# A change to a kernel

A Trainium2 kernel in raw Bass. Each change is traced through the code before it is run; then its result is given, and at the end why.

## The inputs

From the reference program:

~~~python
D_MODEL = 1024
BATCH = 1
SEQ = 512
DEPTH = 1
NSA_HEADS = 8
NSA_KV_GROUPS = 2
NSA_GROUP = NSA_HEADS // NSA_KV_GROUPS
NSA_HEAD_DIM = 64
ROPE_DIM = NSA_HEAD_DIM // 4
ROPE_THETA = 500000.0
CMP_BLOCK = 32
CMP_STRIDE = 16
CMP_HIDDEN = 256
SLC_BLOCK = 64
SLC_TOPK = 16
WINDOW = 512
Q_BLOCK = 128
RET_HEADS = 4
RET_QK_DIM = 128
RET_V_DIM = 256
RET_CHUNK = 128
RET_ROPE_THETA = 10000.0
D_FF = 2816
CONV_WIDTH = 3
EPS = 1e-6
NEG = -1e30
NSA_Q_W = NSA_HEADS * NSA_HEAD_DIM
NSA_KV_W = NSA_KV_GROUPS * NSA_HEAD_DIM
RET_QK_W = RET_HEADS * RET_QK_DIM
RET_V_W = RET_HEADS * RET_V_DIM
IN_SPLITS = (NSA_Q_W, 6 * NSA_KV_W, 3 * NSA_HEADS, RET_QK_W, RET_QK_W, RET_V_W, RET_V_W, 2 * D_MODEL)
IN_PROJ_W = sum(IN_SPLITS)
DEPTH_2 = 2
CHUNK = 64
PLE_DIM = 256
MIX_WIDTH = D_MODEL // 2
POOL_WINDOWS = (2, 4, 8, 16)
POOL_GROUPS = len(POOL_WINDOWS)
POOL_GROUP_DIM = MIX_WIDTH // POOL_GROUPS
ATTN_HEADS = 4
ATTN_HEAD_DIM = MIX_WIDTH // (2 * ATTN_HEADS)
N_BRANCHES = 3
def setup_inputs(seed=0):
    out = dict(first_inputs(seed))
    for name, value in second_inputs(seed + 1).items():
        if name != "x":
            out[name + "_2"] = value
    return out
def setup_inputs(seed=0):
    import zlib
    import numpy as np
    out = dict(_drawn_inputs(seed))
    spreads = {}
    factors = {'cmp_pe_k': 200.0,
     'cmp_pe_v': 8.0,
     'ret_gn_w': 6.121,
     'norm_ffn_w': 2.694,
     'ffn_conv_b': 4.808,
     'lam_k1_2': 5.075,
     'norm_ple_g_2': 3.775}
    for name, (base, spread) in spreads.items():
        noise = np.random.default_rng([zlib.crc32(name.encode()), seed]).standard_normal(out[name].shape)
        drawn = base * np.exp(spread * noise) if base else spread * noise
        out[name] = jnp.asarray(drawn.astype(out[name].dtype))
    for name, factor in factors.items():
        out[name] = (out[name] * factor).astype(out[name].dtype)
    return out
~~~

## The kernel

This version passes the check below. Parts that the changes do not touch are left out, as marked.

~~~python
from contextlib import ExitStack, contextmanager
import numpy as np
import concourse.bass as bass
from concourse import mybir
F32 = mybir.dt.float32
F32R = mybir.dt.float32r
ALU = mybir.AluOpType
ACT = mybir.ActivationFunctionType
AX = mybir.AxisListType
P = 128
S = 512
QT = S // P
# ... lines 13 to 19 left out
HEADS, KVG, DH = 8, 2, 64
CMP_BLOCK, CMP_STRIDE, CMP_HIDDEN = 32, 16, 256
NCMP = (S - CMP_BLOCK) // CMP_STRIDE + 1
ROPE_DIM, ROPE_THETA = DH // 4, 500000.0
RH, RDK, RDV, RET_THETA = 4, 128, 256, 10000.0
# ... lines 25 to 32 left out
CMP_UNITS = 8
RET_UNITS = 8
# ... lines 35 to 38 left out
U_CMP = NSA_UNITS
U_RET = U_CMP + CMP_UNITS
# ... lines 41 to 52 left out
C1_MIX, C1_FFN, C1_FIN, C1_GN = 0, 8, 16, 24
# ... lines 54 to 62 left out
PAR_N = max(C1_N, C2_N)
# ... lines 64 to 69 left out
N_RET, N_LAYER = 85, 308
POOLED = [1, 0, 1, 0]
SWAP_RET = [(i + 16) % 32 for i in range(32)]
class Count:
    def __init__(self, start=0):
        self.base, self.k = start, 0
    def now(self):
        return self.base + self.k
    def due(self, n=1):
        self.k += n
        return self.now()
    def up(self, n=1):
        self.k += n
        return n
@contextmanager
def repeat(eng, n, rises):
    start = [(t.base, t.k) for t, _ in rises]
    with eng.Fori(0, n) as i:
        for (t, rise), (base, k) in zip(rises, start):
            t.base, t.k = base + i * rise + k, 0
        yield i
        for m, (t, rise) in enumerate(rises):
            assert t.k == rise, (f"count {m} of the loop", t.k, rise)
    for (t, rise), (base, k) in zip(rises, start):
        t.base, t.k = base, k + n * rise
def build(nc, stream, xT, tab, decay, rope, par1, par2, pT, out):
    ctx = ExitStack()
    with ctx:
        def sb(name, shape, dt=F32):
            return ctx.enter_context(nc.sbuf_tensor(name, shape, dt))
        def sem(name):
            return ctx.enter_context(nc.semaphore(name))
        bank = [ctx.enter_context(nc.psum_tensor(f"bank{i}", [P, S], F32)) for i in range(2)]
        both = ctx.enter_context(nc.psum_tensor("both", [P, 2 * S], F32))
        bank += [both[:, 0:S], both[:, S:2 * S]]
        bank += [ctx.enter_context(nc.psum_tensor(f"bank{i}", [P, S], F32)) for i in range(4, 8)]
        scores = both[:, :].rearrange("p (e s) -> p e s", e=2)
        b_s0, b_s1, b_cmp, b_o, b_r0, b_r1 = bank[2:8]
# ... lines 108 to 112 left out
        y_hi = sb("y_hi", [P, 12, S], F32R)
        y_lo = sb("y_lo", [P, 12, S], F32R)
        h = sb("h", [P, KD, S])
        m = sb("m", [P, KD, S])
        par = sb("par", [P, PAR_N])
        cst = sb("cst", [P, K_N])
        rstd = sb("rstd", [P, S])
        ssum = sb("ssum", [P, S])
# ... lines 121 to 123 left out
        tile_c = sb("tile_c", [P, S])[:, :]
        prob = sb("prob", [P, 2, S])
        pt = sb("pt", [P, 2, S])
        small = sb("small", [P, 64])
        mix_gain = sb("mix_gain", [P, LAYERS * KD])
        work = sb("work", [P, 9 * S + 288])
# ... lines 130 to 132 left out
        tile_a, tile_b, tile_d = ta[:, 16:], tb[:, 16:], td[:, 16:]
        eps = small[:, 60:61]
        decay_t = h[:, 0:4, :]
        rope_cn, rope_sn, rope_cr, rope_sr = (h[:, 4 + i, :] for i in range(4))
        def w1(at, n):
            return work[:, at:at + n]
        k_sw = [w1(g * S, S) for g in range(KVG)]
# ... lines 140 to 146 stand in the diff
        gn = w1(at + 160, QT * 24).rearrange("p (i c) -> p i c", c=24)
        gates = small[:, 28:52].rearrange("p (i c) -> p i c", c=6)
        final_gain, start_gain, start_root = (small[:, 28 + 8 * i:36 + 8 * i] for i in range(3))
        eps_squared = small[:, 61:62]
        hid = w1(at + 256, 128).rearrange("p (k c) -> p k c", c=64)
        hidden_rows = (tile_c, tile_b)
        pc = w1(at + 384, 32)
        ptc = w1(at + 416, P)
        rq, rk = h[:, 4, :], h[:, 5, :]
        qt, q_turned = tile_d, m[:, 7, :]
        xc_hi = [y_hi[:, 2 * i:2 * i + 2, :].rearrange("p a s -> p (a s)")[:, 0:992]
# ... lines 158 to 187 left out
        y_tile_ready = sem("y_tile_ready")
# ... lines 189 to 193 left out
        to_transpose = sem("to_transpose")
        transposed = sem("transposed")
        gelu_ready = sem("gelu_ready")
        root_inverted = sem("root_inverted")
# ... lines 198 to 203 stand in the diff
        max_ready = sem("max_ready")
        exp_ready = sem("exp_ready")
        probs_ready = sem("probs_ready")
        probs_transposed = sem("probs_transposed")
        probs_copied = sem("probs_copied")
        values_added = sem("values_added")
        attention_out_read = sem("attention_out_read")
        attention_out_rounded = sem("attention_out_rounded")
        retention_input_ready = sem("retention_input_ready")
        product_ready = sem("product_ready")
        product_read = sem("product_read")
        vector_step = sem("vector_step")
# ... lines 216 to 222 left out
        def _(sp):
            sp.dma_start(par[:, 0:C1_FFN], par1[:, 0:C1_FFN]).then_inc(first_gain_landed, 16)
# ... lines 225 to 242 left out
        def _(pool):
            def lo_part(u, j):
                s, cols = conv_unit_slot(j)
                pool.wait_ge(hi_done, u + 1)
                for q in range(LO_PARTS):
                    part = slice(cols.start + q * UNIT // LO_PARTS, cols.start + (q + 1) * UNIT // LO_PARTS)
                    pool.tensor_tensor(w_lo[:, s, part], raw[:, s, part], w_hi[:, s, part],
                                       ALU.subtract).then_inc(lo_done, 1)
            with pool.Fori(0, U_RET // 4) as g:
                for j in range(4):
# ... lines 253 to 278 stand in the diff
                    lo_part(g * 4 + j, j)
            for j in range(3):
                lo_part(GROUPS * 4 + j, j)
        @block.scalar
        def _(act):
            def hi_part(u0, j):
                g4 = u0 + (j // 4) * 4
                j %= 4
                s, cols = conv_unit_slot(j)
# ... lines 288 to 290 left out
                act.activation(w_hi[:, s, cols], raw[:, s, cols], ACT.Copy).then_inc(hi_done, 1)
            def ahead(u0, j):
                hi_part(u0, j + 3)
            pre, res = Count(), Count()
            tables = Count(1)
            sump, root = Count(), Count()
            mx, ex = Count(), Count()
            gelu = Count()
            ptp, ptr, pv = Count(), Count(), Count()
            def load_table(func):
                act.wait_ge(table_loaded, tables.now())
                act.activation(small[:, 54:55], small[:, 55:56], func)\
                    .then_inc(table_loaded, tables.up())
            def tile_root(dst, src, scale, load=True, floor=eps):
                if load:
                    load_table(ACT.Sqrt)
                act.wait_ge(square_sum_done, sump.due())
                act.activation(dst, src, ACT.Sqrt, bias=floor, scale=scale)\
                    .then_inc(root_ready, root.up())
            def square(k, scale=1.0):
                act.activation(m[:, k, :], h[:, k, :], ACT.Square, scale=scale).then_inc(x_square_ready, 1)
            def operand_hi(k, gain):
                act.activation(a_hi[:, k, :], h[:, k, :], ACT.Copy, scale=gain).then_inc(hi_tile_ready, 1)
# ... lines 314 to 316 left out
            act.activation(w_hi[:, 0, 0:UNIT], raw[:, 0, 0:UNIT], ACT.Copy).then_inc(hi_done, 1)
# ... lines 318 to 322 left out
            act.dma_start(par[:, C1_FFN:C1_N], par1[:, C1_FFN:C1_N]).then_inc(parameters_landed, 16)
# ... lines 324 to 340 left out
            act.activation(gn, gn, ACT.Sigmoid).then_inc(activated, res.up())
            for j in range(CMP_UNITS):
                if j in (4, 7):
                    load_table(ACT.Gelu_apprx_tanh)
                    kv = j // 6
                    act.wait_ge(evac, U_CMP + kv * 4 + 8)
                    act.activation(hidden_rows[kv][0:KVG * NCMP, 0:CMP_HIDDEN],
                                   hidden_rows[kv][0:KVG * NCMP, 0:CMP_HIDDEN], ACT.Gelu_apprx_tanh)\
# ... lines 349 to 354 stand in the diff
                    ins = act.activation(dst, src, ACT.Exp, bias=small[:, b:b + 1], scale=last_scale,
                                         accum_out=small[:, b + 4:b + 5])
                ins.then_inc(exp_ready, ex.up())
            def copy_transposed(parts):
                act.wait_ge(values_added, pv.due())
                act.wait_ge(probs_transposed, ptp.due())
# ... lines 361 to 368 stand in the diff
                    n = (i + 1) * P
# ... lines 370 to 384 stand in the diff
            for half in range(2):
# ... lines 386 to 391 stand in the diff
                    act.wait_ge(evac, U_YB + j + 5)
                    act.activation(tile_a, tile_a, ACT.Sigmoid).then_inc(activated, res.up())
            run(U_MIX, MIX_UNITS)
            tile_root(rstd[:, :], b_r1[:, :], 1.0 / D)
            act.wait_ge(to_activate, pre.due())
            act.activation(start_root, start_root, ACT.Sqrt, bias=eps).then_inc(activated, res.up())
            act.wait_ge(activated, res.now())
# ... lines 399 to 403 left out
            for c in FFN_CHUNKS:
                with repeat(act, c // 2, [(pre, 2), (res, 2)]) as b:
                    for j in range(4):
                        ahead(b * 4 + u, j)
                        if j % 2 == 1:
                            act.wait_ge(to_activate, pre.due())
                            act.activation(tile_c, tile_c, ACT.Silu).then_inc(activated, res.up())
# ... lines 411 to 424 left out
            for layer in range(LAYERS):
                ul = layer * L_UNITS + U_L
                act.wait_ge(parameters_used, layer + 1)
                act.dma_start(par[:, 0:C2_N], par2[layer]).then_inc(parameters_landed, 16)
# ... lines 429 to 433 left out
                act.activation(lam, lam, ACT.Exp).then_inc(activated, res.up())
# ... lines 435 to 498 left out
        def _(pe):
            pe.sem_inc(unit_done, 4)
            pe.sem_inc(values_added, 1)
            a_rdy, y_rdy = Count(), Count()
            sums, sump = Count(), Count()
            tin, tout = Count(), Count()
            cx, cp = Count(), Count()
            score, prb, ptp, ptr, pv = (Count() for _ in range(5))
            ofree = Count()
            rin, rps, rfree = Count(), Count(), Count()
            def product(dst, w, rhs_hi, rhs_lo, nk, first=None, start=True, stop=True, ks=None, read=None):
                s, c0 = w
                for k in (range(nk) if ks is None else ks):
                    if first is not None:
                        first(k)
                    cols = slice(c0 + k * P, c0 + (k + 1) * P)
# ... lines 515 to 521 left out
            def unit(u0, j, lag, dsts, rhs, nk, first=None, start=True, stop=True, read=None):
                s, cols = conv_unit_slot(j)
                pe.wait_ge(lo_done, u0 * LO_PARTS + (j + 1) * LO_PARTS)
                pe.wait_ge(evac, u0 + (j + 5 - lag))
                hi, lo = rhs
# ... lines 527 to 543 left out
            def transposes(dst, src, n=QT):
                pe.wait_ge(to_transpose, tin.due())
# ... lines 546 to 564 left out
            for j in range(NSA_UNITS):
                unit(0, j, 4, [bank4(j)], a_op(), 8 if j < 11 else 1, x_tile if j == 0 else None)
                if j == 0:
                    pe.wait_ge(x_square_ready, KD)
                    pe.matmul(b_r1[:, :], ones, m[:, KD - 1, :], start=False, stop=True,
                              skip_group_check=True).then_inc(square_sum_done, sump.up())
# ... lines 571 to 576 left out
            def hidden_unit(kv, q):
                j = kv * 4 + q
                s, cols = conv_unit_slot(j)
# ... lines 580 to 597 left out
            def compress(kv):
                pe.wait_ge(hidden_ready, kv + 1)
                w2 = par[:, C1_W2 + kv * 128:C1_W2 + (kv + 1) * 128].rearrange("p (k d) -> p k d", d=DH)
                for g in range(KVG):
                    for k in range(2):
# ... lines 603 to 606 left out
                        else:
                            ins = pe.matmul(b_r1[0:NCMP, g * DH:(g + 1) * DH], hc, w2[:, k, :],
                                            start=k == 0, stop=k == 1)
                ins.then_inc(compressed, cp.up())
            pe.wait_ge(y_tile_ready, y_rdy.due())
            for q in range(4):
                hidden_unit(0, q)
            pe.wait_ge(y_tile_ready, y_rdy.due())
            for q in range(4):
                hidden_unit(1, q)
                if q == 1:
                    hidden_transposes(0)
# ... lines 619 to 629 stand in the diff
                def ret_transposes(dst, src):
                    pe.wait_ge(retention_input_ready, rin.due())
                    for a in range(QT):
                        ins = pe.transpose(dst[:, a * P:(a + 1) * P], src[:, a * P:(a + 1) * P], ident)
                    ins.then_inc(product_ready, rps.up())
                def ret_values(e, dst):
                    at = 0
                    for a in range(QT):
                        n = S - a * P
                        ins = pe.matmul(dst[:, a * P:S], rv[:, a, e * P:(e + 1) * P], rp[:, at:at + n],
                                        start=a == 0, stop=a == QT - 1, skip_group_check=True)
                        at += n
                    ins.then_inc(product_ready, rps.up())
                def attention_scores(j):
# ... lines 644 to 646 left out
                    cols = slice(i * P, (i + 1) * P)
                    pe.matmul(b_cmp[:, 0:NCMP], qt[rows, cols], kc[rows, 0:NCMP], start=True, stop=True)
                    for half, dst in enumerate((b_s0, b_s1)):
                        at = slice(half * DH, (half + 1) * DH)
                        ins = pe.matmul(dst[:, 0:n], (q_turned if half != g else qt)[at, cols],
                                        k_sw[g][at, 0:n], start=True, stop=True)
                    ins.then_inc(scores_ready, score.up())
                def attention_transposes(j):
                    pe.wait_ge(probs_ready, prb.due())
# ... lines 656 to 658 left out
                    pe.transpose(b_cmp[0:NCMP, 0:P], pc[:, 0:NCMP], ident)\
                        .then_inc(probs_transposed, ptp.up())
                def attention_values(j):
                    g, i = j // QT, j % QT
                    if i == 0:
                        pe.wait_ge(attention_out_read, ofree.due())
# ... lines 665 to 667 left out
                    for a in range(i + 1):
                        for half in range(2):
                            rows = slice(half * DH, (half + 1) * DH)
                            ins = pe.matmul(b_o[rows, col], v_sw[g][:, a, rows], pt[:, half, a * P:(a + 1) * P],
                                            start=half == 1 and a == 0, stop=a == i, skip_group_check=True)
                    ins.then_inc(values_added, pv.up())
                def retention_products(j):
                    if j == 2:
                        pe.wait_ge(retention_input_ready, rin.due())
                        ret_scores(0, b_r0)
                        ret_scores(1, b_r1)
                    if j == 3:
                        pe.wait_ge(product_read, rfree.due())
                        ret_transposes(b_r0, tile_c)
# ... lines 682 to 697 stand in the diff
                def beside(j, k):
                    if k == 3 and j > 2:
                        retention_products(j - 1)
                    if k == (5 if j % QT > 1 else 6):
                        attention_transposes(j)
                attention_scores(0)
                for j in range(RET_UNITS):
# ... lines 705 to 707 left out
                    pe.wait_ge(probs_copied, ptr.due())
                    if j < RET_UNITS - 1:
# ... lines 710 to 715 left out
            def together(u0, ways, late, rhs, nk, first, lags=()):
                hi, lo = rhs
                for part in (range(nk - late), range(nk - late, nk)):
                    for j in range(ways):
                        s, cols = conv_unit_slot(j)
# ... lines 721 to 735 left out
            pe.wait_ge(attention_out_rounded, KVG * RH)
            pairs(U_YA, YA_UNITS, y_op(8), 4)
            for j in range(YB_UNITS):
                if j == 1:
                    pe.wait_ge(y_tile_ready, y_rdy.due(RH * 2))
# ... lines 741 to 753 left out
            for layer in range(LAYERS):
# ... lines 755 to 761 left out
                def attention_scores(s):
                    hd, i = s // QT, s % QT
                    n = (i + 1) * P
                    if i == 0:
                        pe.wait_ge(retention_input_ready, rin.due())
# ... lines 767 to 770 left out
                    ins.then_inc(scores_ready, score.up())
# ... lines 772 to 815 left out
                for slot in range(16):
                    unit(ul + L_MIX, slot, 2, [bank[slot % 2][:, :]], a_op(), 8,
                         lambda k, slot=slot: mixed(slot, k))
# ... lines 819 to 850 left out
        def _(dve):
# ... lines 852 to 855 left out
            a_rdy, y_rdy = Count(), Count()
            pre, res, root = Count(), Count(), Count()
            sums = Count()
            tin, tout = Count(), Count()
            cp = Count()
            score, mx, ex, prb, pv = (Count() for _ in range(5))
            pv.k = 1
            ofree, rounded = Count(1), Count()
            rin, rps, rfree = Count(), Count(), Count()
# ... lines 865 to 938 left out
            for kv in range(2):
                scaled(tile_a, bank4(kv), 0, kv)
                t16 = tile_a.rearrange("p (c r) -> p c r", r=CMP_STRIDE)
                for g in range(KVG):
                    for par_ in range(2):
                        for half in range(2):
                            src = t16[g * DH:(g + 1) * DH, half:half + NCMP, par_::2]
# ... lines 946 to 956 left out
                V.tensor_tensor(xc_lo[kv], xc, xc_hi[kv], ALU.subtract)\
                    .then_inc(y_tile_ready, y_rdy.up())
                V.wait_ge(y_tile_ready, y_rdy.now())
# ... lines 960 to 980 left out
            def hidden_in(kv):
                arrive(U_CMP, kv * 4 + 3)
                V.tensor_copy(hidden_rows[kv][0:KVG * NCMP, 0:CMP_HIDDEN],
                              bank[kv][0:KVG * NCMP, 0:CMP_HIDDEN]).then_inc(evac, 4)
# ... lines 985 to 995 left out
            V.tensor_copy(kc[:, 0:NCMP], b_r0[:, 0:NCMP]).then_inc(vector_step, steps.up())
            hidden_out(1)
            V.wait_ge(compressed, cp.due())
            V.tensor_copy(vc[0:NCMP, :], b_r1[0:NCMP, 0:P]).then_inc(vector_step, steps.up())
            V.wait_ge(activated, res.due())
            def maxima(i, mask, scale, cmp=0):
                n = (i + 1) * P
                V.wait_ge(scores_ready, score.due())
# ... lines 1004 to 1011 left out
                V.tensor_reduce(small[:, 8 + cmp:10 + cmp], scores[:, :, 0:n], AX.X, ALU.max)\
                    .then_inc(vector_step, steps.up())
                if cmp:
                    V.tensor_reduce(small[:, 8:9], b_cmp[:, 0:NCMP], AX.X, ALU.max)\
                        .then_inc(vector_step, steps.up())
                V.wait_ge(vector_step, steps.now())
                b = 2 + cmp
                V.tensor_scalar(small[:, 0:b], small[:, 8:8 + b], -scale, None, ALU.mult)\
                    .then_inc(max_ready, mx.up())
# ... lines 1021 to 1038 stand in the diff
                maxima(j % QT, causal, DH ** -0.5, cmp=1)
            def step_probs(t, j):
                g, i = j // QT, j % QT
                n = (i + 1) * P
                V.wait_ge(exp_ready, ex.due())
                V.reciprocal(small[:, 12:15], small[:, 4:7]).then_inc(vector_step, steps.up())
                V.wait_ge(vector_step, steps.now())
                gate = [gates[:, i, 3 * g + b:3 * g + b + 1] for b in range(3)]
                V.scalar_tensor_tensor(out=pc[:, 0:NCMP], in0=pc[:, 0:NCMP], scalar=small[:, 12:13],
                                       in1=cst[:, K_CMPM + i * NCMP:K_CMPM + (i + 1) * NCMP],
                                       op0=ALU.mult, op1=ALU.mult).then_inc(vector_step, steps.up())
                V.tensor_scalar(prob[:, 0, 0:n], prob[:, 0, 0:n], small[:, 13:14], gate[1],
# ... lines 1051 to 1054 left out
                V.tensor_scalar(prob[:, 1, 0:n], prob[:, 1, 0:n], small[:, 14:15], gate[2],
                                ALU.mult, ALU.mult).then_inc(probs_ready, prb.up())
                V.wait_ge(probs_ready, prb.now())
            def unit_in(t, j):
                u0 = t * RET_UNITS + U_RET
                src = bank[j % 2][:, :]
                if j < 2:
                    rope_in(src, u0, j, SWAP_RET)
                elif j in (2, 3):
                    dst = tile_c if j == 2 else tile_b
                    scaled(dst, src, u0, j)
                    V.tensor_copy(small[:, 20:21], dst[:, 0:1])\
                        .then_inc(retention_input_ready, rin.up())
                    V.wait_ge(retention_input_ready, rin.now())
                elif j in (4, 7):
                    scaled(row_tile(m, t * 2 + (j - 4) // 3), src, u0, j)
                else:
                    scaled(rg[:, j - 5, :], src, u0, j)
            p_at = [0, 512, 896, 1152, 1280]
            def decayed(t, a, src):
                n = S - a * P
                V.wait_ge(product_ready, rps.due())
# ... lines 1077 to 1093 stand in the diff
                hi = row_tile(y_hi, t + 8)[rows, :]
                V.tensor_copy(hi, out_rows).then_inc(vector_step, steps.up())
                V.wait_ge(vector_step, steps.now())
# ... lines 1097 to 1127 stand in the diff
                    unit_in(last, 7)
                step_probs(t, j)
                if last is not None and j == 0:
                    attention_out(last, 1)
# ... lines 1132 to 1162 stand in the diff
                                               op0=ALU.mult, op1=ALU.add)\
                            .then_inc(vector_step, steps.up())
                    V.wait_ge(vector_step, steps.now())
                    V.tensor_tensor(tile_a, rq, rq, ALU.mult).then_inc(vector_step, steps.up())
                    V.tensor_tensor(ssum[:, :], rk, rk, ALU.mult).then_inc(vector_step, steps.up())
                    V.wait_ge(vector_step, steps.now())
# ... lines 1169 to 1195 stand in the diff
            for j in range(YA_UNITS):
                arrive(U_YA, j)
                for o in range(2):
                    n = 2 * j + o
                    ins = V.tensor_tensor(m[:, n, :], bank4(n), m[:, n, :], ALU.mult)
# ... lines 1201 to 1206 stand in the diff
                V.wait_ge(activated, res.due())
                arrive(U_YB, 2 * n + 1)
                leave(U_YB, 2 * n + 1, V.tensor_tensor(tile_b, bank4(2 * n + 1), tile_a, ALU.mult))
                V.tensor_tensor(m[:, n, :], m[:, n, :], tile_b, ALU.add)\
                    .then_inc(vector_step, steps.up())
                V.wait_ge(vector_step, steps.now())
                if n == 0:
                    V.wait_ge(y_tile_ready, y_rdy.now())
# ... lines 1215 to 1235 left out
            def operand_lo(layer, k, gain):
                V.wait_ge(hi_tile_ready, layer * KD + k + 1)
                V.scalar_tensor_tensor(out=a_lo[:, k, :], in0=h[:, k, :], scalar=gain, in1=a_hi[:, k, :],
                                       op0=ALU.mult, op1=ALU.subtract).then_inc(a_tile_ready, a_rdy.up())
            def add_square(layer, k):
# ... lines 1241 to 1245 left out
                if k == KD - 1:
                    ins.then_inc(squares_ready, sums.up())
                    V.wait_ge(squares_ready, sums.now())
                else:
                    ins.then_inc(vector_step, steps.up())
            V.memset(ssum[:, 0:1], 0.0).then_inc(vector_step, 1)
# ... lines 1252 to 1254 left out
            for c in FFN_CHUNKS:
                with repeat(V, c // 2, [(steps, 14), (pre, 2), (res, 2), (y_rdy, 2)]) as b:
                    for j in range(2):
# ... lines 1258 to 1278 left out
                        V.wait_ge(activated, res.due())
# ... lines 1280 to 1283 left out
                        hi = y_hi[:, bass.ds(yt, 1), :].rearrange("p a s -> p (a s)")
# ... lines 1285 to 1304 left out
            for layer in range(LAYERS):
# ... lines 1306 to 1356 left out
                def head_inverse(c, parts=2):
                    if c == 0:
                        V.wait_ge(root_ready, root.due())
                    cols = slice(c * S // parts, (c + 1) * S // parts)
# ... lines 1361 to 1383 left out
                def pooled_out(g):
                    V.wait_ge(product_ready, rps.due())
                    scale = par[:, C2_PSCALE + g:C2_PSCALE + g + 1]
# ... lines 1387 to 1487 left out
                def late_norm(n):
# ... lines 1489 to 1492 left out
                    if 15 <= n < 17:
                        cols = slice((n - 15) * S // 2, (n - 14) * S // 2)
# ... lines 1495 to 1595 left out
    half = ROPE_DIM // 2
# ... lines 1597 to 1630 left out
    for at, (k, n) in enumerate(tiles):
# ... lines 1632 to 1638 left out
def _stream(x):
    units = []
    w = x["w_in"][0]
    at = np.cumsum([0, 512, 768, 24, 512, 512, 1024, 1024, 2048])
# ... lines 1643 to 1665 left out
    up, down, t0 = x["w_ffn_up"][0], x["w_ffn_down"][0], 0
# ... lines 1667 to 1671 left out
    for i in range(LAYERS):
        w = x["w_in_2"][i]
        a, cx, cb, cc, q, k, v = (w[:, 512 * j:512 * (j + 1)] for j in range(7))
        gates = w[:, 3584:]
# ... lines 1676 to 1693 left out
    both = np.stack(units).reshape(UNITS // 2, 2, P, UNIT)
# ... lines 1695 to 1728 left out
def kernel(**inputs):
    import concourse.bacc as bacc
    from concourse.bass_utils import run_bass_kernel_spmd
    x = {name: np.asarray(a) for name, a in inputs.items()}
    cst, decay, rope = _tables()
    par1, par2 = _parameters(x)
    arrays = {
# ... lines 1736 to 1742 stand in the diff
    r = run_bass_kernel_spmd(nc, [arrays], core_ids=[0])
    got = np.asarray(r.results[0]["outT"])
    return np.ascontiguousarray(got.transpose(1, 0, 2).reshape(D, S).T).reshape(1, S, D)
~~~

## The check

Each version is built for the chip and then run in the instruction-level simulator with its race detector on. The run must end, and the outputs must be finite and agree with the reference within bounds. A version can fail by a data race, a semaphore race, a deadlock, NaN or inf, wrong values, a read of memory that it has not written, or a refusal by the build. The simulator fills memory that was never written with NaN and refuses most reads of bytes that still belong to an earlier tile.

## Change 1, to the kernel above

~~~diff
--- before.py
+++ after.py
@@ -140,7 +140,7 @@
         v_sw = [w1((2 + g) * S, S).rearrange("p (a f) -> p a f", f=P) for g in range(KVG)]
         rv = w1(4 * S, 2 * S).rearrange("p (a f) -> p a f", f=RDV)
         rp = w1(6 * S, 1280)
-        rg = rp[:, 0:2 * S].rearrange("p (e s) -> p e s", e=2)
+        rg = sb("rg", [P, 2, S])[:, :, :]
         at = 6 * S + 1280
         kc = w1(at, 32)
         vc = w1(at + 32, P)
@@ -198,6 +198,10 @@
         output_gated = sem("output_gated")
         output_scaled = sem("output_scaled")
         output_rounded = sem("output_rounded")
+        lower_half_copied = sem("lower_half_copied")
+        value_rows_copied = sem("value_rows_copied")
+        outputs_copied = sem("outputs_copied")
+        query_turned = sem("query_turned")
         hidden_ready = sem("hidden_ready")
         compressed = sem("compressed")
         scores_ready = sem("scores_ready")
@@ -253,26 +257,28 @@
                     lo_part(g * 4 + j, j)
             for j in range(3):
                 lo_part(U_RET + j, j)
-            with pool.Fori(0, RH) as t:
-                for j in range(3, RET_UNITS + 3):
-                    lo_part(t * RET_UNITS + U_RET + j, j % 4)
+            def quarters():
+                return [(e, slice(c * S // 2, (c + 1) * S // 2)) for e in range(2) for c in range(2)]
+            def gate_output(t):
                 pool.wait_ge(activated, t + 2)
                 pool.wait_ge(squares_ready, t + 1)
-                pool.tensor_tensor(rg[:, 0, :], rg[:, 0, :], rq, ALU.mult).then_inc(output_gated, 1)
-                pool.tensor_tensor(rg[:, 1, :], rg[:, 1, :], rk, ALU.mult).then_inc(output_gated, 1)
-                pool.wait_ge(output_gated, t * 2 + 2)
-                pool.tensor_tensor(rg, rg, small[:, 24:26].unsqueeze(2).to_broadcast([P, 2, S]), ALU.mult)\
-                    .then_inc(output_scaled, 1)
-                pool.wait_ge(output_scaled, t * 3 + 1)
+                for e, cols in quarters():
+                    pool.tensor_tensor(rg[:, e, cols], rg[:, e, cols], (rq, rk)[e][:, cols], ALU.mult)\
+                        .then_inc(output_gated, 1)
+            def scale_output(t):
+                pool.wait_ge(output_gated, 4 * t + 4)
                 pool.wait_ge(root_inverted, t + 1)
-                for e in range(2):
-                    pool.tensor_tensor(rg[:, e, :], rg[:, e, :], tile_c, ALU.mult)\
+                for e, cols in quarters():
+                    pool.tensor_tensor(rg[:, e, cols], rg[:, e, cols], ssum[:, cols], ALU.mult)\
                         .then_inc(output_scaled, 1)
-                pool.wait_ge(output_scaled, t * 3 + 3)
-                hi, lo = (y[:, bass.ds(t * 2, 2), :] for y in (y_hi, y_lo))
-                pool.tensor_copy(hi, rg).then_inc(output_rounded, 1)
-                pool.wait_ge(output_rounded, t + 1)
-                pool.tensor_tensor(lo, rg, hi, ALU.subtract).then_inc(y_tile_ready, 2)
+            for t in range(RH):
+                for j in range(3, RET_UNITS + 3):
+                    if j == 6 and t > 0:
+                        scale_output(t - 1)
+                    if j == 10:
+                        gate_output(t)
+                    lo_part(t * RET_UNITS + U_RET + j, j % 4)
+            scale_output(RH - 1)
             lo_part(U_YA + 3, 3)
             with pool.Fori(U_YA // 4 + 1, GROUPS) as g:
                 for j in range(4):
@@ -349,6 +355,11 @@
                         .then_inc(gelu_ready, gelu.up())
                 ahead(U_CMP, j)
             load_table(ACT.Exp)
+            def turn_query(t):
+                for g in range(KVG):
+                    act.activation(q_turned[g * DH:(g + 1) * DH, :], m[(1 - g) * DH:(2 - g) * DH, t + 3, :],
+                                   ACT.Copy).then_inc(query_turned, 1)
+            turn_query(0)
             def softmax_step(parts, last_scale):
                 act.wait_ge(max_ready, mx.due())
                 for n, (dst, src, b) in enumerate(parts):
@@ -361,8 +372,20 @@
                 for dst, src in parts:
                     ins = act.activation(dst, src, ACT.Copy)
                 ins.then_inc(probs_copied, ptr.up())
-            with repeat(act, RH, [(res, 1), (mx, 8), (ex, 8), (ptp, 8), (ptr, 8), (pv, 8),
-                                  (sump, 1), (root, 1), (tables, 2)]) as t:
+            def lower_half():
+                act.wait_ge(values_added, pv.now() + 1)
+                act.activation(tile_a[0:DH, :], b_o[DH:P, :], ACT.Copy).then_inc(lower_half_copied, 1)
+            def output_hi(t):
+                act.wait_ge(output_scaled, 4 * t + 4)
+                for e in range(2):
+                    act.activation(y_hi[:, 2 * t + e, :], rg[:, e, :], ACT.Copy, scale=small[:, 24 + e:25 + e])\
+                        .then_inc(output_rounded, 1)
+            def value_rows(e, src):
+                act.wait_ge(product_ready, rps.now())
+                act.activation(rv[:, :, e * P:(e + 1) * P], src[:, :].rearrange("p (a f) -> p a f", f=P),
+                               ACT.Copy).then_inc(value_rows_copied, 1)
+            rps = Count()
+            for t in range(RH):
                 u0 = t * RET_UNITS + U_RET
                 for j in range(RET_UNITS):
                     i = j % QT
@@ -370,15 +393,34 @@
                     softmax_step([(pc[:, 0:NCMP], b_cmp[:, 0:NCMP], 0),
                                   (prob[:, 0, 0:n], b_s0[:, 0:n], 1),
                                   (prob[:, 1, 0:n], b_s1[:, 0:n], 2)], DH ** -0.5)
+                    if j == 4 or j == 0 and t > 0:
+                        lower_half()
                     ahead(u0, j)
+                    if j == 4:
+                        rps.up(3)
+                        value_rows(0, b_r0)
+                    if j == 5:
+                        rps.up(3)
+                        value_rows(1, b_r1)
+                        if t > 0:
+                            output_hi(t - 1)
+                    if j == 6:
+                        rps.up(2)
+                        act.wait_ge(product_ready, rps.now())
+                        act.activation(rq, b_r0[:, :], ACT.Copy).then_inc(outputs_copied, 1)
+                        act.activation(rk, b_r1[:, :], ACT.Copy).then_inc(outputs_copied, 1)
+                        rps.up(1)
+                    if j == 7 and t < RH - 1:
+                        turn_query(t + 1)
                     if j == 7:
                         act.wait_ge(evac, u0 + 11)
                         act.activation(rg, rg, ACT.Silu).then_inc(activated, res.up())
                     copy_transposed([(pt[:, :, 0:n], scores[:, :, 0:n]),
                                      (ptc[0:NCMP, :], b_cmp[0:NCMP, 0:P])])
                     if j == 7:
-                        tile_root(tile_c, b_r1[:, :], 1.0 / RDV)
+                        tile_root(ssum[:, :], b_r1[:, :], 1.0 / RDV)
                         load_table(ACT.Exp)
+            lower_half()
             act.wait_ge(tables_used, 1)
             act.dma_start(h[:, :, :], xT).then_inc(x_landed, 16)
             act.wait_ge(to_activate, pre.due())
@@ -386,6 +428,7 @@
                 act.activation(m[:, 4 * half:4 * half + 4, :], m[:, 4 * half:4 * half + 4, :],
                                       ACT.Sigmoid).then_inc(activated, res.up())
             run(U_YA, YA_UNITS)
+            output_hi(RH - 1)
             for j in range(YB_UNITS):
                 ahead(U_YB, j)
                 if j % 2 == 0:
@@ -619,11 +662,10 @@
             compress(0)
             hidden_transposes(1)
             compress(1)
-            with repeat(pe, RH, [(score, 8), (prb, 8), (ptp, 8), (ptr, 8), (pv, 8), (ofree, 2),
-                                 (rin, 4), (rps, 9), (rfree, 8), (sums, 1), (sump, 1),
-                                 (tin, 1)]) as t:
+            for t in range(RH):
                 u0 = t * RET_UNITS + U_RET
                 pe.wait_ge(to_transpose, tin.due())
+                pe.wait_ge(query_turned, KVG * (t + 1))
                 def ret_scores(a, dst):
                     pe.matmul(dst[:, 0:S - a * P], rk[:, a * P:(a + 1) * P], rq[:, a * P:S],
                                      start=True, stop=True).then_inc(product_ready, rps.up())
@@ -682,16 +724,17 @@
                         pe.wait_ge(product_read, rfree.due())
                         ret_scores(2, b_r1)
                     if j == 4:
-                        pe.wait_ge(product_read, rfree.due())
+                        pe.wait_ge(value_rows_copied, 2 * t + 1)
                         ret_scores(3, b_r0)
                         pe.wait_ge(product_read, rfree.due())
                         ret_transposes(b_r1, tile_b)
                     if j == 5:
-                        pe.wait_ge(product_read, rfree.due(2))
+                        pe.wait_ge(product_read, rfree.due())
+                        pe.wait_ge(value_rows_copied, 2 * t + 2)
                         ret_values(0, b_r0)
                         ret_values(1, b_r1)
                     if j == 6:
-                        pe.wait_ge(product_read, rfree.due(2))
+                        pe.wait_ge(outputs_copied, 2 * t + 2)
                         pe.wait_ge(retention_input_ready, rin.due())
                         pe.matmul(b_r0[:, :], ones, tile_c, start=True, stop=True)\
                             .then_inc(product_ready, rps.up())
@@ -1021,18 +1064,14 @@
                 V.wait_ge(max_ready, mx.now())
             causal = cst[:, K_CAUSAL:K_CAUSAL + P]
             def row_tile(x, n):
-                return x[:, bass.ds(n, 1), :].rearrange("p a s -> p (a s)")
+                return x[:, n, :]
             def next_query(t):
-                q = row_tile(m, t + 3)
-                for g in range(KVG):
-                    V.tensor_copy(q_turned[g * DH:(g + 1) * DH, :], q[(1 - g) * DH:(2 - g) * DH, :])\
-                        .then_inc(vector_step, steps.up())
-                V.tensor_copy(qt, q).then_inc(to_transpose, tin.up())
-                V.wait_ge(vector_step, steps.now())
+                V.tensor_copy(qt, row_tile(m, t + 3)).then_inc(to_transpose, tin.up())
                 V.wait_ge(to_transpose, tin.now())
             def next_gates(t):
                 for g in range(KVG):
-                    V.tensor_copy(gates[:, :, 3 * g:3 * g + 3], gn[:, :, bass.ds(t * 3 + 12 * g, 3)])\
+                    at = 3 * t + 12 * g
+                    V.tensor_copy(gates[:, :, 3 * g:3 * g + 3], gn[:, :, at:at + 3])\
                         .then_inc(vector_step, steps.up())
                 V.wait_ge(vector_step, steps.now())
             def step_maxima(j):
@@ -1077,17 +1116,10 @@
                 V.tensor_tensor(rp[:, p_at[a]:p_at[a + 1]], src[:, 0:n], row_tile(decay_t, t)[:, 0:n],
                                 ALU.mult).then_inc(product_read, rfree.up())
                 V.wait_ge(product_read, rfree.now())
-            def value_rows(e, src):
-                V.wait_ge(product_ready, rps.due())
-                V.tensor_copy(rv[:, :, e * P:(e + 1) * P], src[:, :].rearrange("p (a f) -> p a f", f=P))\
-                    .then_inc(product_read, rfree.up())
-                V.wait_ge(product_read, rfree.now())
             def attention_out(t, g):
                 rows = slice(g * DH, (g + 1) * DH)
                 low, out_rows = tile_a[0:DH, :], tile_a[rows, :]
-                V.wait_ge(values_added, pv.due(4))
-                V.tensor_copy(low, b_o[DH:P, :]).then_inc(vector_step, steps.up())
-                V.wait_ge(vector_step, steps.now())
+                V.wait_ge(lower_half_copied, 2 * t + g + 1)
                 V.tensor_tensor(out_rows, b_o[0:DH, :], low, ALU.add)\
                     .then_inc(attention_out_read, ofree.up())
                 V.wait_ge(attention_out_read, ofree.now())
@@ -1097,31 +1129,35 @@
                 V.tensor_tensor(row_tile(y_lo, t + 8)[rows, :], out_rows, hi, ALU.subtract)\
                     .then_inc(attention_out_rounded, rounded.up())
                 V.wait_ge(attention_out_rounded, rounded.now())
-            def inverse_root(t, half):
-                if half == 0:
+            def inverse_root(t, quarter):
+                if quarter == 0:
                     V.wait_ge(root_ready, root.due())
-                    V.reciprocal(tile_c[:, 0:S // 2], tile_c[:, 0:S // 2])\
-                        .then_inc(vector_step, steps.up())
-                    return
-                V.wait_ge(vector_step, steps.now())
-                V.reciprocal(tile_c[:, S // 2:], tile_c[:, S // 2:]).then_inc(root_inverted, 1)
-                V.wait_ge(root_inverted, t + 1)
-                res.due()
-                y_rdy.up(2)
-            def outputs_in():
-                V.wait_ge(product_ready, rps.due(2))
-                V.tensor_copy(rq, b_r0[:, :]).then_inc(product_read, rfree.up())
-                V.wait_ge(product_read, rfree.now())
-                V.tensor_copy(rk, b_r1[:, :]).then_inc(product_read, rfree.up())
-                V.wait_ge(product_read, rfree.now())
+                cols = slice(quarter * P, (quarter + 1) * P)
+                ins = V.reciprocal(ssum[:, cols], ssum[:, cols])
+                if quarter < 3:
+                    ins.then_inc(vector_step, steps.up())
+                else:
+                    V.wait_ge(vector_step, steps.now())
+                    ins.then_inc(root_inverted, 1)
+                    V.wait_ge(root_inverted, t + 1)
+                    res.due()
+            def output_lo(t):
+                V.wait_ge(output_rounded, 2 * t + 2)
+                for e in range(2):
+                    V.scalar_tensor_tensor(out=y_lo[:, 2 * t + e, :], in0=rg[:, e, :],
+                                           scalar=small[:, 24 + e:25 + e], in1=y_hi[:, 2 * t + e, :],
+                                           op0=ALU.mult, op1=ALU.subtract).then_inc(y_tile_ready, y_rdy.up())
+                V.wait_ge(y_tile_ready, y_rdy.now())
+            def outputs_in(t):
+                V.wait_ge(outputs_copied, 2 * t + 2)
+                rps.due(2)
                 V.tensor_tensor(tile_c, rq, rk, ALU.add).then_inc(retention_input_ready, rin.up())
                 V.wait_ge(retention_input_ready, rin.now())
-            def slot(t, j, last=None):
+            def slot(t, j):
+                last = t - 1 if t > 0 else None
                 step_maxima(j)
-                if j == 7 and last is None:
+                if j == 7 and t < RH - 1:
                     next_query(t + 1)
-                if j == 3:
-                    V.wait_ge(y_tile_ready, y_rdy.now())
                 if j > 0 and j != 6:
                     unit_in(t, j - 1)
                 elif j == 0 and last is not None:
@@ -1132,31 +1168,31 @@
                 if j == 4:
                     attention_out(t, 0)
                 if last is not None and j == 1:
-                    V.wait_ge(output_gated, last * 2 + 2)
+                    V.wait_ge(output_gated, 4 * last + 4)
                 if j == 1:
                     rope_out(rq, rope_cr, rope_sr).then_inc(vector_step, steps.up())
                 if j == 2:
                     rope_out(rk, rope_cr, rope_sr).then_inc(retention_input_ready, rin.up())
                     V.wait_ge(retention_input_ready, rin.now())
-                if last is not None and j < 2:
-                    inverse_root(last, j)
                 if j == 3:
                     decayed(t, 0, b_r0)
                     decayed(t, 1, b_r1)
+                if last is not None and j < 4:
+                    inverse_root(last, j)
                 if j == 4:
-                    value_rows(0, b_r0)
+                    rps.due()
                     decayed(t, 2, b_r1)
                 if j == 5:
                     decayed(t, 3, b_r0)
-                    value_rows(1, b_r1)
+                    rps.due()
                 if j == 6:
-                    outputs_in()
+                    if last is not None:
+                        output_lo(last)
+                    outputs_in(t)
                     unit_in(t, 5)
                 if j == 7:
                     V.wait_ge(product_ready, rps.due())
-                    if last is not None:
-                        V.wait_ge(y_tile_ready, y_rdy.now())
-                    V.tensor_copy(small[:, 24:26], par[:, bass.ds(t * 2 + C1_GN, 2)])\
+                    V.tensor_copy(small[:, 24:26], par[:, C1_GN + 2 * t:C1_GN + 2 * t + 2])\
                         .then_inc(vector_step, steps.up())
                     for o in (rq, rk):
                         V.scalar_tensor_tensor(out=o, in0=b_r0[:, :], scalar=-1.0 / RDV, in1=o,
@@ -1169,27 +1205,19 @@
                     V.tensor_tensor(ssum[:, :], ssum[:, :], tile_a, ALU.add)\
                         .then_inc(squares_ready, sums.up())
                     V.wait_ge(squares_ready, sums.now())
-                    if last is None:
+                    if t < RH - 1:
                         next_gates(t + 1)
             next_query(0)
             next_gates(0)
-            for j in range(3):
-                slot(0, j)
-            with repeat(V, RH - 1, [(steps, N_RET), (score, 8), (mx, 8), (ex, 8), (prb, 8), (pv, 8),
-                                    (ofree, 2), (rounded, 2), (rin, 4), (rps, 9), (rfree, 8), (sums, 1), (root, 1),
-                                    (res, 1), (y_rdy, 2), (tin, 1)]) as t:
-                for j in range(3, 8):
+            for t in range(RH):
+                for j in range(RET_UNITS):
                     slot(t, j)
-                for j in range(3):
-                    slot(t + 1, j, t)
-            for j in range(3, 8):
-                slot(RH - 1, j, RH - 2)
             unit_in(RH - 1, 7)
             attention_out(RH - 1, 1)
             V.tensor_copy(small[:, 21:22], m[:, 7, 0:1]).then_inc(to_activate, pre.up())
-            for half in range(2):
-                inverse_root(RH - 1, half)
-            V.wait_ge(output_gated, 2 * RH)
+            for quarter in range(4):
+                inverse_root(RH - 1, quarter)
+            V.wait_ge(output_gated, 4 * RH)
             V.tensor_copy(small[:, 20:21], rq[:, 0:1]).then_inc(tables_used, 1)
             V.wait_ge(to_activate, pre.now())
             V.wait_ge(activated, res.due(2))
@@ -1201,6 +1229,7 @@
                     if o == 0:
                         ins.then_inc(vector_step, steps.up())
                 leave(U_YA, j, ins)
+            output_lo(RH - 1)
             merged = [8, 9, 10, 11, 4, 5, 6, 7]
             for n in range(KD):
                 scaled(tile_a, bank4(2 * n), U_YB, 2 * n)
@@ -1736,7 +1765,7 @@
         "stream": _stream(x), "xT": _turned(x["x"][0]), "tab": cst, "decay": decay, "rope": rope,
         "par1": par1, "par2": par2, "pT": np.stack([_turned(p[0]) for p in x["p_2"]]),
     }
-    nc = bacc.Bacc("TRN2", target_bir_lowering=False, num_devices=1)
+    nc = bacc.Bacc("TRN2", target_bir_lowering=False, num_devices=1, dynamic_dma_scratch_size=1024)
     args = [nc.dram_tensor(name, a.shape, F32, kind="ExternalInput").ap() for name, a in arrays.items()]
     out = nc.dram_tensor("outT", (P, KD, S), F32, kind="ExternalOutput").ap()
     build(nc, *args, out)
~~~

### Trace

1. The hunks in order.
- `rg` leaves `rp` (in `work`) and becomes its own SBUF tensor, 2·512·4 = 4096 bytes per partition.
- Four semaphores are added: `lower_half_copied`, `value_rows_copied`, `outputs_copied`, `query_turned`.
- Pool is unrolled. `gate_output` and `scale_output` work in quarters, and the root comes from `ssum` instead of `tile_c`. The gain and the rounding leave Pool.
- ACT gains `turn_query`, `lower_half`, `value_rows`, the copies into `rq`/`rk`, and `output_hi`. Its loop is unrolled and its root goes to `ssum`.
- PE is unrolled and waits on three of the new semaphores.
- DVE loses those copies, gains `output_lo`, takes the reciprocal in four parts, and is unrolled. Its `pv.due(4)` is gone.
- `dynamic_dma_scratch_size=1024` is added.

2. Space. The growth is 4096 bytes, and the Trainium skill (SBUF) puts the descriptor scratch at 16 KiB by default. Asking for 1024 bytes should free more than `rg` takes. The full total cannot be formed. Printed DMAs go through `sp` and `act`, which the skill calls HWDGE, with no SBUF ring.

3. `product_ready` within one head. PE raises it for scores 0 and 1 (1, 2), transpose to `b_r0` (3), scores 2 (4), scores 3 (5), transpose to `b_r1` (6), values (7, 8), mean (9). ACT waits 3 at j=4, 6 at j=5, 8 at j=6, then adds 1. DVE takes 1 and 2, skips 3, takes 4 and 5, skips 6, then `rps.due(2)` gives 8 and slot 7 takes 9. All three sides gain 9 per head; for t=3 ACT waits 30, 33 and 35.

4. `product_read` now rises only in `decayed`, four per head. PE takes one `due()` before each of: transpose to `b_r0`, scores 2, transpose to `b_r1`, values. That is four. Is `b_r0` overwritten by scores 3 before its value rows are read? `pe.wait_ge(value_rows_copied, 2 * t + 1)` stands in front. Is `b_r1` overwritten by values? `value_rows_copied, 2 * t + 2` stands there. The mean matmul into `b_r0` waits `outputs_copied, 2 * t + 2`, and both ACT copies count toward it.

5. Does ACT blocking at j=4 close a cycle? It wants product 3, issued by PE in loop trip 4 at k=3, before `attention_transposes(4)`. PE needs `decayed(0)` from DVE slot 3 and `tile_c` from `unit_in(t, 2)`, also slot 3. Neither needs ACT beyond exp 3. At j=5, product 6 needs value rows 0 (ACT j=4) and `decayed(2)` (DVE slot 4). At j=6, product 8 needs `decayed(3)` (slot 5) and value rows 1. Each comes from an earlier step, so no cycle forms.

6. `lower_half` counts. PE seeds `values_added` with 1. At j=4 of t=0 ACT's `pv.now()` is 4, so it waits 5: four value steps done. At t=1, j=0 it waits 9; after the loop, 33. The copies raise `lower_half_copied` to 1; 2, 3; 4, 5; 6, 7; 8. DVE waits `2 * t + g + 1`: 1, 2, 3, ..., 8. PE's next write to `b_o` waits `attention_out_read`, raised after DVE's add, which itself follows the ACT read.

7. Can ACT overwrite live `tile_a`? At j=4 and j=0 it has passed `max_ready`, after all earlier DVE slots. Between there and `attention_out`, the printed lines write `tile_b`, `m`, `prob`, `pc` or `small`, not `tile_a`. The copy after the loop has no `max_ready` wait, and DVE slot 7 of t=3 writes `tile_a` with `rq` squared. ACT's preceding `tile_root` waits `square_sum_done`, and that sum needs the finished `ssum`, whose add was the last reader of `tile_a`. That orders it.

8. `turn_query(0)` reads `m[:, 3, :]` and writes `m[:, 7, :]` with no wait of its own. Earlier on ACT stands `act.wait_ge(evac, U_CMP + kv * 4 + 8)` with kv=1, i.e. U_CMP+12, met by `hidden_in(1)`. DVE work before that is complete, and the printed DVE lines after it touch `kc` and `vc`. For t+1 at j=7, `max_ready` of step 7 implies scores 7 finished reading `q_turned`. PE waits `KVG * (t + 1)`: 2, 4, 6, 8, against two rises per call. The source tiles are 4, 5, 6 for t+1 = 1, 2, 3. `unit_in` writes tile 6 only in slot 5 of t=3, after scores that used the turned copy. The 64-partition shift starts at 0 or 64.

9. Pool order for t=1: lo parts of units 3, 4, 5, then `scale_output(0)` waits `root_inverted` 1, raised in DVE slot 3. Slot 3 needs units up to 3, whose lo parts exist. ACT at j=5 waits `output_scaled` 4, which Pool gives. `gate_output(t)` at j=10 waits the Silu and the squares, both slot 7 work, needing units up to 7; Pool has already served 9. No cycle. The skill (GPSIMD) warns that Pool instructions are no barrier between cores. Here each core reads its own partitions, and `output_gated` is waited before scaling anyway.

10. `ssum` lifetime. PE finishes reading before `square_sum_done`; ACT then writes the root. DVE inverts parts 0 to 3 in slots 0 to 3. The next DVE write is slot 7, after `output_lo` in slot 6, whose `output_rounded` wait implies Pool's scaling is done. `rope_in` and `rope_out` bodies are left out, so use of `ssum` as scratch there cannot be judged.

11. In `inverse_root` the `vector_step` wait comes after the fourth reciprocal. Does Pool then see parts 0 to 2? In heads 0 to 2 a `step_maxima` wait lies between. For t=3 all four run back to back, and `root_inverted` is attached to the last. The skill (PSUM) calls the VectorE queue strict FIFO, and updates fire on completion. The four parts are disjoint, and no vector instruction reads another's result. The printed `softmax_step` relies on the same shape, though that is no proof by itself.

12. `rg` and the gains. `unit_in(t, 5)` rewrites `rg[:, 0]` after `output_lo(last)` and its `y_tile_ready` wait. `small[:, 24:26]` changes only in slot 7, later still. `rq` is rewritten by `rope_out` in slot 1 after `output_gated, 4 * last + 4`. `output_hi` uses tiles 2t, 2t+1 of `y_hi`, whose compress readers finished long before.

13. The tail. ACT does `run(U_YA)`, then `output_hi(3)` waits 16. Pool's scaling waits `root_inverted` 4, issued by DVE before YA. DVE's `output_lo(3)` follows YA and brings `y_tile_ready` to its tenth rise, the eighth from `output_lo`, as PE's `due(RH * 2)` expects. The reload of `h` waits `tables_used`, after `output_gated` 16. DVE's `res` gains 4 as before.

14. DVE's `pv` once gained 32 here and now stays at 1. Were a layer section to wait `values_added` with it, that wait would pass early and race. Those lines are left out, so nothing printed decides it; PE's and ACT's own counts stay right.

15. Weighing. Printed counts, lifetimes and wait orders all close. The riskiest new access is ACT's write to `tile_a` in `lower_half`, closed by `act.wait_ge(max_ready, mx.due())` and, after the loop, by the `square_sum_done` wait. The unseen uses of DVE's `pv` and of `ssum` leave a real residue, a data race being the likeliest alternative. The forecast is a pass.

Verdict before the run: it passes the check (chance of passing: 70 in 100).

### Result

The version failed with a data race.

~~~text
PsumBankConflict: PSUM bank conflict (core 0): DVE READ(bank5) and the earlier PE WRITE(bank5) both use PSUM bank 5, partitions 0-31, and nothing orders them: the earlier instruction is PE instruction #4404 and engine DVE is only synchronized with PE instructions through #4400.
Prior Instruction I-6714 :  PE Matmult out=[dt.float32@bank5_set+384:[[512, 128], [1, 128]]] in=[dt.float32@pt_set+384:[[1024, 128], [1, 128]], dt.float32@m_set+2432:[[4096, 128], [1, 128]]] start_tensor_calc=False stop_tensor_calc=True tile_size=(128, 128) tile_position=(0, 0)  update:S[values_added]++1
Current Instruction I-15437 : DVE TensorCopy wait:S[values_added]>=5 out=[dt.float32@tile_c_set:[[512, 128], [1, 512]]] in=[dt.float32@bank5_set:[[512, 128], [1, 512]]]  update:S[attention_out_read]++1
~~~

## Trying a fix

Step 14 found it: 5 in `values_added>=5` is DVE's seed of 1 plus 4, where 33 plus 4, 37, is due. Hence bank 5 is read with only PE #4400 covered, not #4404. The repair must restore four counts per `attention_out`, eight calls, without a new wait.

~~~diff
--- before.py
+++ after.py
@@ -1120,4 +1120,5 @@
                 rows = slice(g * DH, (g + 1) * DH)
                 low, out_rows = tile_a[0:DH, :], tile_a[rows, :]
+                pv.up(4)
                 V.wait_ge(lower_half_copied, 2 * t + g + 1)
                 V.tensor_tensor(out_rows, b_o[0:DH, :], low, ALU.add)\
~~~

Eight calls of `attention_out` add 32, so `pv` leaves the heads at 33 and the later wait becomes 37, as before the change. Nothing is emitted and no space is taken. DVE's `rps`, `rfree`, `res` and `y_rdy` already match their partners. The race stopped the run in a layer section, so a later fault or wrong values could still be hidden, but the printed counts give no sign of one. Chance of passing: 88 in 100.

The patched version passed the check.

The pass confirms that DVE's tally was the fault on this check; the patched version was not run on a chip. `pv.up(4)` cures it: it emits no instruction and gives up no overlap and no part of the change. A single `pv.up(32)` after the head loop would also do. The try's "33 plus 4, 37" and "in a layer section" rest on a left-out DVE line, inferred from the message.

## Why change 1 failed

The rule, from the code, is that before a wait is next built from a `Count`, it must have advanced by every rise of its semaphore that its engine has passed over, even where the engine no longer waits. Before the change `V.wait_ge(values_added, pv.due(4))` did both; the loop's `(pv, 8)` carried 24 of the 32 over its three trips, and the calls outside it made up the rest.

A chip could be harmed: the Trainium skill's PSUM page says a TensorE write and a VectorE read of one bank and quadrant at once raise `PSUM_COLLISION`, and the colliding read mostly gets wrong data. Even without an overlap in time, the copy may read an unfinished sum.

The trace in hindsight. Step 14 reached the cause and then set it aside, closing on "nothing printed decides it". It left open that the tally might have no later user.

The printed code argued against that. The `for layer in range(LAYERS)` part of PE has its own `attention_scores`, raising `scores_ready` for a second attention whose result must leave PSUM. The diff itself also keeps bare advances where waits moved to ACT: `rps.due()` in slots 4 and 5, and `rps.due(2)` in `outputs_in`. `pv` alone got none. Step 15 then ranked this as residue, although a stale threshold would be met early on every schedule. Its claim that the printed counts all close was false for DVE's `pv`, by step 14's own numbers.

Step 6 checked the new semaphore and ACT's thresholds, but not what the removed DVE wait did to its tally. Step 11 rested partly on FIFO order and a similar shape in `softmax_step`. The patched version keeps those lines, and its simulator pass does not settle the chip.

To carry over. When a wait moves to another engine and its text also advanced a running count, total that count on the old engine at the end of the section against the semaphore's rises. A shortfall lets the next wait built from it pass early.
